# A change to a kernel

A Trainium2 kernel in Tile for eight cores. Each change is traced through the code before it is run; then its result is given, and at the end why.

## The inputs

From the reference program:

~~~python
D_MODEL = 2048
BATCH = 1
SEQ = 1024
DEPTH = 1
D_MIX = D_MODEL
POOL_WIDTH = D_MIX // 2
N_POOL_GROUPS = 4
POOL_GROUP_WIDTH = POOL_WIDTH // N_POOL_GROUPS
POOL_WINDOWS = (2, 4, 8, 16)
ATTN_WIDTH = D_MIX - POOL_WIDTH
HEAD_DIM = 128
N_HEADS = ATTN_WIDTH // HEAD_DIM
N_KV_HEADS = 2
HEAD_GROUP = N_HEADS // N_KV_HEADS
IDX_HEADS = 16
IDX_DIM = 64
TOPK_MAX = 256
ATTN_BLOCK = 128
N_BUCKETS = 32
MAX_DISTANCE = 128
N_GROUPS = 4
EXPERTS_PER_GROUP = 8
N_EXPERTS = N_GROUPS * EXPERTS_PER_GROUP
TOPK_EXPERTS = 2
D_EXPERT = D_MODEL // 4
MOE_BLOCK = 128
EPS = 1e-6
NEG_INF = -1e30
P_IN = (POOL_WIDTH + N_HEADS * HEAD_DIM + 2 * N_KV_HEADS * HEAD_DIM
        + IDX_HEADS * IDX_DIM + IDX_DIM + IDX_HEADS)
kernel_name = "hybrid_pool_dsa_hmoe_block"
_drawn_inputs = setup_float32
def setup_float32(seed: int = 0) -> dict:
    key = jax.random.key(0)
    ks = jax.random.split(key, 20)
    f32 = jnp.float32
    nrm = lambda k, shape, sc: jax.random.normal(k, shape, f32) * sc
    return {
        "x": nrm(ks[0], (BATCH, SEQ, D_MODEL), 1.0),
        "c": nrm(ks[1], (BATCH, D_MODEL), 1.0),
        "w_ada": nrm(ks[2], (DEPTH, D_MODEL, 6 * D_MODEL), 0.5 * D_MODEL ** -0.5),
        "b_ada": nrm(ks[3], (DEPTH, 6 * D_MODEL), 0.02),
        "g_mix": 1.0 + nrm(ks[4], (DEPTH, D_MODEL), 0.05),
        "w_in": nrm(ks[5], (DEPTH, D_MODEL, P_IN), D_MODEL ** -0.5),
        "w_pool": nrm(ks[6], (DEPTH, N_POOL_GROUPS, POOL_GROUP_WIDTH, POOL_GROUP_WIDTH), POOL_GROUP_WIDTH ** -0.5),
        "pool_scale": 1.0 + nrm(ks[7], (DEPTH, POOL_WIDTH), 0.1),
        "rel_bias": nrm(ks[8], (N_BUCKETS, N_HEADS), 0.5),
        "w_out": nrm(ks[9], (DEPTH, D_MIX, D_MODEL), D_MIX ** -0.5),
        "g_ffn": 1.0 + nrm(ks[10], (DEPTH, D_MODEL), 0.05),
        "w_group": nrm(ks[11], (DEPTH, D_MODEL, N_GROUPS), D_MODEL ** -0.5),
        "b_group": nrm(ks[12], (DEPTH, N_GROUPS), 0.01),
        "w_router": nrm(ks[13], (DEPTH, D_MODEL, N_EXPERTS), D_MODEL ** -0.5),
        "b_router": nrm(ks[14], (DEPTH, N_EXPERTS), 0.01),
        "w_gate": nrm(ks[15], (DEPTH, N_EXPERTS, D_MODEL, D_EXPERT), D_MODEL ** -0.5),
        "w_up": nrm(ks[16], (DEPTH, N_EXPERTS, D_MODEL, D_EXPERT), D_MODEL ** -0.5),
        "w_down": nrm(ks[17], (DEPTH, N_EXPERTS, D_EXPERT, D_MODEL), D_EXPERT ** -0.5),
        "g_final": 1.0 + nrm(ks[18], (D_MODEL,), 0.05),
    }
def setup_float32(seed=0):
    import zlib
    import numpy as np
    out = dict(_drawn_inputs(seed))
    spreads = {}
    factors = {'g_mix': 3.957, 'rel_bias': 4.409, 'g_ffn': 3.101, 'b_group': 8.0, 'b_router': 8.0}
    for name, (base, spread) in spreads.items():
        noise = np.random.default_rng([zlib.crc32(name.encode()), seed]).standard_normal(out[name].shape)
        drawn = base * np.exp(spread * noise) if base else spread * noise
        out[name] = __import__('jax').numpy.asarray(drawn.astype(out[name].dtype))
    for name, factor in factors.items():
        out[name] = (out[name] * factor).astype(out[name].dtype)
    return out
def setup_inputs():
    return {k: jnp.asarray(v).astype(jnp.bfloat16) for k, v in setup_float32(0).items()}
~~~

## The kernel

This version passes the check below. Parts that the changes do not touch are left out, as marked.

~~~python
import math
from contextlib import ExitStack
import numpy as np
import ml_dtypes
import concourse.bass as bass
from concourse import mybir
from concourse.kernels.custom_comms.mesh import (
    tile_mesh_allgather_device,
    tile_mesh_alltoall_device,
)
BF = mybir.dt.bfloat16
F32 = mybir.dt.float32
F16 = mybir.dt.float16
U32 = mybir.dt.uint32
I32 = mybir.dt.int32
ALU = mybir.AluOpType
ACT = mybir.ActivationFunctionType
X = mybir.AxisListType.X
bf16 = ml_dtypes.bfloat16
RG = [list(range(8))]
CORES = ("core_a", "core_b", "hbm")
EPS = 1e-6
NEG = -1e30
TOPK = 256
N_BISECT = 14
DBG = None
def input_shard_spec():
    return {
        "x": (None, CORES, None),
        "c": (None, CORES),
        "w_ada": (None, CORES, None),
        "w_gate": (None, CORES, None, None),
        "w_up": (None, CORES, None, None),
        "w_down": (None, CORES, None, None),
    }
def _bucket_onehot():
    d = np.maximum(1023 - np.arange(2048), 0)
    rf = np.maximum(d, 1).astype(np.float32)
    large = 16 + (np.log(rf / np.float32(16)) / np.float32(math.log(8.0)) * np.float32(16)).astype(np.int32)
    large = np.minimum(large, 31)
    b = np.where(d < 16, d, large)
    return (np.arange(32)[:, None] == b[None, :]).astype(bf16)
def _pool_tables():
    tab = np.zeros((8, 128, 4, 3, 128), np.float32)
    t = np.arange(128)
    for pid in range(8):
        for g, w in enumerate((2, 4, 8, 16)):
            cnt = np.minimum(128 * pid + t + 1, w).astype(np.float32)
            inv = (np.float32(1) / cnt).astype(np.float32)
            win = (t[:, None] <= t[None, :]) & (t[:, None] > t[None, :] - w)
            W = (win * inv[None, :] - np.eye(128, dtype=np.float32))[::-1]
            Wh = W.astype(bf16).astype(np.float32)
            tab[pid, :, g, 0] = Wh
            tab[pid, :, g, 1] = W - Wh
            if pid > 0:
                rel = -1 - np.arange(16)
                P = (rel[:, None] > t[None, :] - w) * inv[None, :]
                tab[pid, 16 * (pid - 1):16 * pid, g, 2] = P
    return tab.reshape(8, 128, 4 * 3 * 128).astype(bf16)
def kernel(tc, ins, outs):
    with tc.manual_schedule(engines={mybir.EngineType.PE, mybir.EngineType.SP}):
        emit(tc, ins, outs)
def emit(tc, ins, outs):
    nc = tc.nc
    V, S, PE, G, SP = nc.vector, nc.scalar, nc.tensor, nc.gpsimd, nc.sync
# ... lines 66 to 78 left out
    d_pid = nc.inline_tensor(pidt, name="k_pid")
    pid = nc.partition_id()
    def dbg(name, ap):
        if DBG is None:
            return
        t = nc.dram_tensor("dbg_" + name, list(ap.shape), ap.dtype)
        G.dma_start(out=t[:], in_=ap)
    def after(inst, *deps):
        for d in deps:
            tc.add_manual_dep(inst.ins, d.ins.name, mybir.DependencyInfo(
                mybir.DependencyClass.Sync, mybir.DependencyReason.DATA), reason="issue order")
        return inst
    with tc.sbuf_pool(name="w", bufs=5) as wp, tc.sbuf_pool(name="p", bufs=1) as pool, ExitStack() as late, \
            tc.psum_pool(name="ps", bufs=2) as psb, tc.psum_pool(name="ps2", bufs=4) as pss, \
            tc.tile_pool(name="dr", bufs=1, space=bass.MemoryType.DRAM) as dr:
        def T(shape, dt, name, bufs=1, tag=None):
            return pool.tile(shape, dt, name=name, tag=tag or name, bufs=bufs)
# ... lines 96 to 99 left out
        def A1(shape, dt, name, bufs=1, tag=None):
            return pool1.tile(shape, dt, name=name, tag=tag or name, bufs=bufs)
        def A(shape, dt, name, bufs=1, tag=None):
            return cur[0].tile(shape, dt, name=name, tag=tag or name, bufs=bufs)
        def f4k(shape, dt, name):
            return A1(shape, dt, name, bufs=4, tag="f4k")
        def W(name, second=False):
            return wpools[1 if second else 0].tile([128, 8192], BF, name=name, tag="w")
        def PB(name, shape=(128, 1024), dt=F32):
            return psb.tile(list(shape), dt, name=name, tag="big")
        def PS(name, shape=(128, 512), dt=F32):
            return pss.tile(list(shape), dt, name=name, tag="sm")
        stream = []
        def bulk(out, in_, *deps):
            d = SP.dma_start(out=out, in_=in_)
            if len(stream) >= 2:
                after(d, stream[-2])
            after(d, *deps)
            stream.append(d)
            return d
        def bulk2(out, in_, n, *deps, first=()):
            h = n // 4
            for i in range(4):
                bulk(out[:, i * h:(i + 1) * h], in_[:, i * h:(i + 1) * h], *(first if i == 0 else deps if i == 3 else ()))
        cT = T([128, 2], BF, "cT")
        S.dma_start(out=cT[:], in_=ins["c"][0].rearrange("(k p) -> p k", p=128), allow_slow_non_contiguous=True)
        xb = T([128, 2048], BF, "xb")
        xb_dma = SP.dma_start(out=xb[:], in_=ins["x"][0])
        pidc = T([128, 288], F32, "pidc")
        S.dma_start(out=pidc[:], in_=d_pid[bass.ds(pid, 1)].rearrange("o p f -> (o p) f"))
        identf, antif = pidc[:, 32:160], pidc[:, 160:288]
        bias_rows = T([128, 128], BF, "bias_rows")
        G.dma_start(out=bias_rows[0:96, :], in_=ins["b_ada"][0].rearrange("(r f) -> r f", f=128))
        G.dma_start(out=bias_rows[96:112, :], in_=ins["g_mix"][0].rearrange("(r f) -> r f", f=128))
        G.dma_start(out=bias_rows[112:128, :], in_=ins["g_ffn"][0].rearrange("(r f) -> r f", f=128))
        cb = T([128, 512], BF, "cb")
        S.dma_start(out=cb[:], in_=d_cbf[:])
        ident, J, triu_t, ones_t = (cb[:, i * 128:(i + 1) * 128] for i in range(4))
        wa = {}
        def load_ada(s, *deps):
            t = W(f"wada{s}")
            wv = t[:].rearrange("p (h k n) -> p h k n", h=2, k=2)
            src = ins["w_ada"][0].rearrange("(k p) n -> p k n", p=128)
            for h in range(4):
                c0 = s * 4096 + h * 1024
                bulk(wv[:, h // 2, :, (h % 2) * 1024:(h % 2 + 1) * 1024], src[:, :, c0:c0 + 1024], *(deps if h == 2 else ()))
            wa[s] = wv
        load_ada(0, xb_dma)
        def win_chunk(name, c0, n, *deps):
            t = W(name)
            v = t[:, 0:16 * n].rearrange("p (k n) -> p k n", k=16)
            bulk2(v, ins["w_in"][0].rearrange("(k p) n -> p k n", p=128)[:, :, c0:c0 + n], 16, *deps)
            return v
        cf = T([128, 2], F32, "cf")
        V.tensor_copy(out=cf[:], in_=cT[:])
        ce = T([128, 2], F32, "ce")
        V.tensor_scalar(out=ce[:], in0=cf[:], scalar1=-1.0, scalar2=80.0, op0=ALU.mult, op1=ALU.min)
        S.activation(out=ce[:], in_=ce[:], func=ACT.Exp)
        V.tensor_scalar(out=ce[:], in0=ce[:], scalar1=1.0, scalar2=None, op0=ALU.add)
        V.reciprocal(out=ce[:], in_=ce[:])
        sil = T([128, 2], F32, "sil")
        V.tensor_tensor(out=sil[:], in0=cf[:], in1=ce[:], op=ALU.mult)
        silb = T([128, 2, 2], BF, "silb")
        V.tensor_copy(out=silb[:, :, 0], in_=sil[:])
        V.tensor_tensor(out=silb[:, :, 1], in0=sil[:], in1=silb[:, :, 0], op=ALU.subtract)
        modT = T([128, 96], F32, "modT")
        def mod_section(slot0, nslots, mid=None):
            n = nslots * 32
            src = T([128, n], F32, f"mod_src{slot0}")
            for s in range(slot0, slot0 + nslots):
                ps = PB(f"ps_mod{s}", (128, 64))
                for ct in range(32):
                    for k in range(2):
                        PE.matmul(ps[:, 2 * ct:2 * ct + 2],
                                  lhsT=wa[s][:, ct // 16, k, (ct % 16) * 128:(ct % 16 + 1) * 128],
                                  rhs=silb[:, k, :], start=(k == 0), stop=(k == 1))
                last = V.tensor_reduce(out=src[:, (s - slot0) * 32:(s - slot0 + 1) * 32],
                                       in_=ps[:].rearrange("p (c two) -> p c two", two=2), axis=X, op=ALU.add)
                yield
            allp = A1([128, 8, n], F32, f"mod_all{slot0}", tag="mod_all")
            c0 = slot0 * 32
            tile_mesh_allgather_device(tc, allp[:], src[:], "R p f -> S p R f", replica_groups=RG, stream="mod")
            if mid is not None:
                mid()
            yield last
            V.tensor_reduce(out=modT[:, c0:c0 + n], in_=allp[:].rearrange("p r c -> p c r"), axis=X, op=ALU.add)
            V.tensor_tensor(out=modT[:, c0:c0 + n], in0=modT[:, c0:c0 + n], in1=bT[:, c0:c0 + n], op=ALU.add)
        def bias_columns():
            psT = PS("ps_bias", (128, 128), BF)
            PE.transpose(psT[:], bias_rows[:], ident)
            V.tensor_copy(out=bT[:], in_=psT[:])
        bT = T([128, 128], F32, "bT")
        def rsqrt(ss, name, steps=3):
            v = T([128, 1], F32, f"v_{name}")
            y = T([128, 1], F32, f"r_{name}")
            t = T([128, 1], F32, f"t_{name}")
            V.tensor_scalar(out=v[:], in0=ss, scalar1=1.0 / 2048, scalar2=EPS, op0=ALU.mult, op1=ALU.add)
            V.tensor_scalar(out=t[:].bitcast(I32), in0=v[:].bitcast(I32), scalar1=1, scalar2=None,
                            op0=ALU.logical_shift_right)
            V.tensor_scalar(out=y[:].bitcast(I32), in0=t[:].bitcast(I32), scalar1=-1.0, scalar2=float(0x5f3759df),
                            op0=ALU.mult, op1=ALU.add)
            V.tensor_scalar(out=v[:], in0=v[:], scalar1=-0.5, scalar2=None, op0=ALU.mult)
            for _ in range(steps):
                V.tensor_scalar(out=t[:], in0=y[:], scalar1=y[:], scalar2=v[:], op0=ALU.mult, op1=ALU.mult)
                V.scalar_tensor_tensor(out=y[:], in0=t[:], scalar=1.5, in1=y[:], op0=ALU.add, op1=ALU.mult)
            return y
        def warm(n):
            ps = PB("ps_warm", (128, 512))
            for i in range(n):
                PE.matmul(ps[:], lhsT=cb[:, 0:128], rhs=cb[:], start=(i == 0), stop=(i == n - 1))
        m0 = mod_section(0, 1, bias_columns)
        next(m0)
        mod0 = next(m0)
        xn_t = W("xn")
        xn = xn_t[:].bitcast(F32)[:, 0:2048]
        ss1 = T([128, 1], F32, "ss1")
        S.activation(out=xn, in_=xb[:], func=ACT.Square, accum_out=ss1[:])
        r1 = rsqrt(ss1[:], "1")
        for i in range(2):
            V.tensor_scalar(out=xn[:, i * 1024:(i + 1) * 1024], in0=xb[:, i * 1024:(i + 1) * 1024], scalar1=r1[:],
                            scalar2=None, op0=ALU.mult)
        hhi = A1([128, 16, 128], BF, "hhi")
        hlo = A1([128, 16, 128], BF, "hlo")
        xts = []
        for q in range(0, 16, 4):
            ps = PS(f"ps_h{q}")
            for j in range(4):
                PE.transpose(ps[:, j * 128:(j + 1) * 128], xn[:, (q + j) * 128:(q + j + 1) * 128], antif)
            xts.append(ps)
        warm(9)
        next(m0, None)
        sh1 = modT[:, 0:16]
        a1 = T([128, 16], F32, "a1")
        V.scalar_tensor_tensor(out=a1[:], in0=modT[:, 16:32], scalar=1.0, in1=bT[:, 96:112], op0=ALU.add, op1=ALU.mult)
        for q in range(0, 16, 4):
# ... lines 235 to 244 left out
            G.tensor_tensor(out=hlo[:, q:q + 4, :].rearrange("p a b -> p (a b)"), in0=hf, in1=hv, op=ALU.subtract)
        def proj_steps(ps, wv, n, act_t, cut=16, cs=slice(None)):
            order = [(t, k) for ks in (range(cut), range(cut, 16)) for t in act_t for k in ks]
            for i, (t, k) in enumerate(order):
                PE.matmul(ps[:, 0:n], lhsT=t[:, k, :], rhs=wv[:, k, cs], start=(i == 0), stop=(i == 31))
                yield
        def proj(wv, n, psname, act_t=(hhi, hlo)):
            ps = PS(psname)
            for _ in proj_steps(ps, wv, n, act_t):
                pass
            return ps
        d_win = ins["w_in"][0].rearrange("(k p) n -> p k n", p=128)
        wB_t = A1([128, 16, 80], BF, "winB", tag="oh")
        bulk(wB_t[:], d_win[:, :, 3584:3664])
# ... lines 259 to 265 left out
        for q in range(4):
            t = W(f"wout{q}")
            wv = t[:].rearrange("p (k n) -> p k n", k=16)
            bulk2(wv, ins["w_out"][0].rearrange("(k p) n -> p k n", p=128)[:, :, q * 512:(q + 1) * 512], 16)
            wouts.append(wv)
        zer = T([128, 512], BF, "zer")
        G.memset(zer[:], 0.0)
        d_T = []
        def zero_table(*deps):
            t = dr.tile([1152, 512], BF, name=f"d_T{len(d_T)}")
            bulk(t[:].rearrange("(a p) f -> p a f", p=128), zer[:].unsqueeze(1).to_broadcast([128, 9, 512]), *deps)
            d_T.append(t)
        for q in range(3):
            zero_table()
        psC0 = PS("psC0")
        c0_steps = proj_steps(psC0, wC[0], 512, (hhi, hlo))
        for _ in range(16):
# ... lines 283 to 286 left out
        S.copy(out=kif[:, 64:144], in_=psB[:, 0:80])
        wi = kif[:, 128:144]
        for _ in range(8):
# ... lines 290 to 293 left out
        S.copy(out=payi[:, 0:128], in_=psKi[:])
        V.tensor_tensor(out=payi[:, 128:256], in0=psKi[:], in1=payi[:, 0:128], op=ALU.subtract)
        kvi = A1([128, 8, 256], BF, "kvi", tag="kvi")
        tile_mesh_allgather_device(tc, kvi[:], payi[:], "R p f -> S p R f", replica_groups=RG, stream="kvi")
        for _ in c0_steps:
            pass
        oh = A1([32, 1152], BF, "oh", tag="oh")
        after(G.dma_start(out=oh[:], in_=d_oh[:, bass.ds(896 - 128 * pid, 1152)]), kif_i)
        relb = T([32, 8], BF, "relb")
        after(G.dma_start(out=relb[:], in_=ins["rel_bias"][:]), kif_i)
        poolw = A1([128, 4, 3, 128], BF, "poolw")
        after(G.dma_start(out=poolw[:].rearrange("p a b c -> p (a b c)"),
                          in_=d_pool[bass.ds(pid, 1)].rearrange("o p f -> (o p) f")), kif_i)
        wpool = A1([128, 4, 2, 256], BF, "wpool")
        after(G.dma_start(out=wpool[:], in_=ins["w_pool"][0].rearrange("g (k p) d -> p g k d", p=128)), kif_i)
        psc_r = T([8, 128], BF, "psc_r")
        after(G.dma_start(out=psc_r[:], in_=ins["pool_scale"][0].rearrange("(r f) -> r f", f=128)), kif_i)
        wr = T([128, 16, 36], BF, "wr")
        after(G.dma_start(out=wr[:, :, 0:4], in_=ins["w_group"][0].rearrange("(k p) n -> p k n", p=128),
                          allow_slow_non_contiguous=True), kif_i)
        after(G.dma_start(out=wr[:, :, 4:36], in_=ins["w_router"][0].rearrange("(k p) n -> p k n", p=128),
                          allow_slow_non_contiguous=True), kif_i)
        rbb = T([128, 36], BF, "rbb")
        after(G.dma_start(out=rbb[:, 0:4], in_=ins["b_group"][0:1, :].to_broadcast([128, 4])), kif_i)
        after(G.dma_start(out=rbb[:, 4:36], in_=ins["b_router"][0:1, :].to_broadcast([128, 32])), kif_i)
        qin = f4k([128, 16, 2, 64], BF, "qin")
        qiT = A1([128, 16, 128], BF, "qiT")
        def qi_evac(ps, half):
            pv = ps[:].rearrange("p (h d) -> p h d", h=8)
            S.copy(out=qin[:, half * 8:half * 8 + 8, 0, :], in_=pv)
            V.tensor_tensor(out=qin[:, half * 8:half * 8 + 8, 1, :], in0=pv,
                            in1=qin[:, half * 8:half * 8 + 8, 0, :], op=ALU.subtract)
        def qi_transposes(half):
            q = half * 8
            ps = PS(f"psqi{q}", (128, 1024), BF)
            for j in range(8):
                PE.transpose(ps[:, j * 128:(j + 1) * 128], qin[:, q + j].rearrange("p a b -> p (a b)"), ident)
            S.copy(out=qiT[:, q:q + 8, :].rearrange("p a b -> p (a b)"), in_=ps[:])
# ... lines 332 to 334 left out
        S.activation(out=awi[:], in_=wi, func=ACT.Abs)
        S.activation(out=swi[:], in_=wi, func=ACT.Sign)
# ... lines 337 to 342 left out
        def lo_of(dst, ps, hv, name):
            t = A1([128, 512], F32, name, tag="uf", bufs=2)
            S.copy(out=t[:], in_=ps)
            G.tensor_tensor(out=dst, in0=t[:], in1=hv, op=ALU.subtract)
# ... lines 347 to 401 left out
        d_g = dr.tile([8, 1152], BF, name="d_g")
        d_halo_s = dr.tile([16, 2048], BF, name="d_halo_s")
        d_halo = dr.tile([128, 2048], BF, name="d_halo")
        a2 = T([128, 16], F32, "a2")
        sh2 = modT[:, 48:64]
        d_gt = dr.tile([1, 2048], F32, name="d_gt")
# ... lines 408 to 410 left out
        def late_mod():
            V.scalar_tensor_tensor(out=a2[:], in0=modT[:, 64:80], scalar=1.0, in1=bT[:, 112:128], op0=ALU.add, op1=ALU.mult)
            psg = PS("ps_gt", (16, 128))
            PE.transpose(psg[:], modT[:, 32:48], identf)
            gtr = T([16, 128], F32, "gtr")
            V.tensor_copy(out=gtr[:], in_=psg[:])
            G.dma_start(out=d_gt[0].rearrange("(r f) -> r f", f=128), in_=gtr[:])
            wrf = f4k([128, 16, 36], F32, "wrf")
            V.tensor_tensor(out=wrf[:], in0=wr[:], in1=a2[:].unsqueeze(2).to_broadcast([128, 16, 36]), op=ALU.mult)
            S.copy(out=wrs[:, 0], in_=wrf[:])
            V.tensor_tensor(out=wrs[:, 1], in0=wrf[:], in1=wrs[:, 0], op=ALU.subtract)
            V.tensor_copy(out=g2b[:, 0], in_=modT[:, 80:96])
            V.tensor_tensor(out=g2b[:, 1], in0=modT[:, 80:96], in1=g2b[:, 0], op=ALU.subtract)
            shb = T([128, 2, 16], BF, "shb")
            V.tensor_copy(out=shb[:, 0], in_=sh2)
            V.tensor_tensor(out=shb[:, 1], in0=sh2, in1=shb[:, 0], op=ALU.subtract)
            psc_l = PS("ps_lgc", (128, 36))
            for i in range(2):
                for k in range(16):
                    PE.matmul(psc_l[:], lhsT=shb[:, i, k:k + 1].to_broadcast([128, 128]), rhs=wr[:, k, :],
                              start=(i == 0 and k == 0), stop=(i == 1 and k == 15))
            V.tensor_tensor(out=lgc[:], in0=psc_l[:], in1=rbb[:], op=ALU.add)
        def load_bias(h):
            t = A([128, 1024], BF, f"bnat{h}", tag="bnat", bufs=2)
            base = d_g[h:h + 1, 0:1]
            G.dma_start(out=t[:], in_=bass.AP(base.tensor, base.offset, [[1, 128], [1, 1024]]))
            return t
        m1 = mod_section(1, 2)
        filler = work()
        def fill(n):
            for _ in range(n):
                if next(filler, 0) == 0:
                    return False
            return True
        psC1 = PS("psC1")
        c1_steps = proj_steps(psC1, wC[1], 512, (hhi, hlo))
        for n, _ in enumerate(c1_steps):
# ... lines 448 to 471 left out
        M = A([128, 1024], BF, "M")
# ... lines 473 to 522 left out
        for _ in tk_steps:
# ... lines 524 to 530 left out
        V.tensor_copy(out=psc[:], in_=psP[:])
# ... lines 532 to 575 left out
        G.tensor_copy(out=ident16[:], in_=identf)
        def att_scores(h):
            g = h // 4
            bnat = load_bias(h)
            bm = A([128, 1024], BF, f"bm{h}", tag="bm", bufs=2)
            (V if h < 2 else G).tensor_tensor(out=bm[:], in0=bnat[:], in1=M[:], op=ALU.add)
            ps = PB(f"ps_s{h}")
            kh, kl = [], []
            for b in range(2):
                kh.append(kvt[:, 4 * b:4 * b + 4, g * 256:g * 256 + 128])
                kl.append(kvt[:, 4 * b:4 * b + 4, g * 256 + 128:g * 256 + 256])
            o = [ps[:, b * 512:(b + 1) * 512] for b in range(2)]
            for b in range(2):
                PE.matmul(o[b], lhsT=qhi[:, h, :], rhs=kh[b], start=True, stop=False)
                PE.matmul(o[b], lhsT=qhi[:, h, :], rhs=kl[b], start=False, stop=False)
                PE.matmul(o[b], lhsT=qlo[:, h, :], rhs=kh[b], start=False, stop=True)
            nm = T([128, 1], F32, f"nm{h}", tag="nm", bufs=2)
            V.tensor_tensor_reduce(out=ps[:], in0=ps[:], in1=bm[:], scale=-1.0, scalar=3e38, op0=ALU.add, op1=ALU.min,
                                   accum_out=nm[:])
            P = A([128, 1024], F16, f"P{h}", tag="P", bufs=2)
            sm = T([128, 1], F32, f"sm{h}", tag="smx", bufs=2)
            S.activation(out=P[:], in_=ps[:], func=ACT.Exp, scale=-1.0, bias=nm[:], accum_out=sm[:])
            V.reciprocal(out=sm[:], in_=sm[:])
            return P, sm
        def att_pt(h, P):
            pt = PS(f"pt{h}", (128, 1024), F16)
            for j in range(8):
                PE.transpose(pt[:, j * 128:(j + 1) * 128], P[:, j * 128:(j + 1) * 128], ident16[:])
            ph = A([128, 8, 128], F16, f"ph{h}", tag="ph", bufs=2)
            phf = ph[:].rearrange("p a b -> p (a b)")
            S.copy(out=phf[:, 0:384], in_=pt[:, 0:384])
            V.tensor_copy(out=phf[:, 384:1024], in_=pt[:, 384:1024])
            return ph
        def att_pv(h, ph, sm):
            g = h // 4
            po = PS(f"po{h}", (128, 128))
            for j in range(8):
                for i in range(2):
                    PE.matmul(po[:], lhsT=ph[:, j, :], rhs=kvt[:, j, 512 + i * 256 + g * 128:640 + i * 256 + g * 128],
                              start=(j == 0 and i == 0), stop=(j == 7 and i == 1))
            V.tensor_scalar(out=of[:, h * 128:(h + 1) * 128], in0=po[:], scalar1=sm[:], scalar2=None, op0=ALU.mult)
        def o_transpose(q):
            ps = PS(f"ps_oT{q}")
            for j in range(4):
                PE.transpose(ps[:, j * 128:(j + 1) * 128], of[:, (q + j) * 128:(q + j + 1) * 128], antif)
            hv = mixh[:, 8 + q:12 + q, :].rearrange("p a b -> p (a b)")
            S.copy(out=hv, in_=ps[:])
            V.tensor_tensor(out=mixl[:, 8 + q:12 + q, :].rearrange("p a b -> p (a b)"), in0=ps[:], in1=hv,
                            op=ALU.subtract)
        Ps, phs = {0: att_scores(0), 1: att_scores(1)}, {}
        pool_windows()
        phs[0] = att_pt(0, Ps[0][0])
        Ps[2] = att_scores(2)
        att_pv(0, phs[0], Ps[0][1])
        phs[1] = att_pt(1, Ps[1][0])
        pool_project()
        next(m1, None)
        late_mod()
        ph1.close()
        wpools.append(late.enter_context(tc.sbuf_pool(name="w2", bufs=3, side="right", reuse_waits="tile")))
        def load_expert(e, *deps):
            tg, tu, td = (W(f"{n}{e}", e == 0) for n in ("wg", "wu", "wd"))
            wg = tg[:].rearrange("p (k n) -> p k n", k=16)
            wu = tu[:].rearrange("p (k n) -> p k n", k=16)
            wd = td[:].rearrange("p (k n) -> p k n", k=4)
            bulk2(wg, ins["w_gate"][0, e].rearrange("(k p) n -> p k n", p=128), 16, first=deps)
            bulk2(wu, ins["w_up"][0, e].rearrange("(k p) n -> p k n", p=128), 16)
            bulk2(wd, ins["w_down"][0, e].rearrange("(k p) n -> p k n", p=128), 4)
            return wg, wu, wd
        wexp = {0: load_expert(0)}
        for h in range(3, 8):
            Ps[h] = att_scores(h)
            att_pv(h - 2, phs[h - 2], Ps[h - 2][1])
            phs[h - 1] = att_pt(h - 1, Ps[h - 1][0])
            if h == 6:
                o_transpose(0)
        att_pv(6, phs[6], Ps[6][1])
        phs[7] = att_pt(7, Ps[7][0])
        att_pv(7, phs[7], Ps[7][1])
        dbg("of", of[:])
        ph2.close()
        cur[0] = late.enter_context(tc.sbuf_pool(name="pb", bufs=1, reuse_waits="tile"))
        gt1b = A([128, 2048], F32, "gt1b", tag="gtb")
        G.dma_start(out=gt1b[:], in_=d_gt[0:1, :].to_broadcast([128, 2048]))
        x1 = A([128, 2048], F32, "x1")
        x1b = A([128, 2048], BF, "x1b")
        ss2 = T([128, 5], F32, "ss2")
        d_xn = dr.tile([1024, 2048], BF, name="d_xn")
        wexp[1] = load_expert(1)
        nmm = [0]
        psr = PS("psr", (128, 36))
        def x1_transposes(k0, n):
            pt = PS(f"ps_x1T{k0}")
            c = slice(0, n * 128)
            for j in range(n):
                PE.transpose(pt[:, j * 128:(j + 1) * 128], x1[:, (k0 + j) * 128:(k0 + j + 1) * 128], identf)
            th = A([128, 4, 128], BF, f"th{k0}", tag="th", bufs=2)
            tl = A([128, 4, 128], BF, f"tl{k0}", tag="tl", bufs=2)
            thf = th[:].rearrange("p a b -> p (a b)")
            S.copy(out=thf[:, c], in_=pt[:, c])
            V.tensor_tensor(out=tl[:].rearrange("p a b -> p (a b)")[:, c], in0=pt[:, c], in1=thf[:, c], op=ALU.subtract)
            return th, tl
        def router_mm(k0, n, tt):
            th, tl = tt
            for l_, w_ in ((th, 0), (th, 1), (tl, 0)):
                for j in range(n):
                    PE.matmul(psr[:], lhsT=l_[:, j, :], rhs=wrs[:, w_, k0 + j, :], start=(nmm[0] == 0),
                              stop=(nmm[0] == 47))
                    nmm[0] += 1
        def residual(ps, c0, n, i):
            cs = slice(c0, c0 + n)
            V.tensor_tensor(out=x1[:, cs], in0=ps[:, 0:n], in1=gt1b[:, cs], op=ALU.mult)
            V.tensor_tensor(out=x1[:, cs], in0=x1[:, cs], in1=xb[:, cs], op=ALU.add)
            sq = A([128, 512], BF, f"sq{i}", tag="y", bufs=4)
            S.activation(out=sq[:, 0:n], in_=x1[:, cs], func=ACT.Square, accum_out=ss2[:, i:i + 1])
        pieces = [(0, 0, 512), (1, 0, 512), (2, 0, 512), (3, 0, 256), (3, 256, 256)]
        prev = None
        for i, (q, o, n) in enumerate(pieces):
            c0 = q * 512 + o
            ps = PS(f"ps_wo{i}")
            for m, _ in enumerate(proj_steps(ps, wouts[q], n, (mixh, mixl), 12 if i == 0 else 16, slice(o, o + n))):
                if i == 0 and m == 8:
                    o_transpose(4)
                if i and m == (12 if n == 512 else 14):
                    tt = x1_transposes(*prev)
                if i and m == (24 if n == 512 else 30):
                    router_mm(*prev, tt)
            residual(ps, c0, n, i)
            prev = (c0 // 128, n // 128)
            if o + n == 512:
                cs = slice(q * 512, (q + 1) * 512)
                if q < 3:
                    G.tensor_copy(out=x1b[:, cs], in_=x1[:, cs])
                else:
                    G.tensor_copy(out=x1b[:, c0 - o:c0], in_=x1[:, c0 - o:c0])
                    S.copy(out=x1b[:, c0:c0 + n], in_=x1[:, c0:c0 + n])
                tile_mesh_allgather_device(tc, d_xn[:, cs], x1b[:, cs], "R p c -> S (R p) c", replica_groups=RG,
                                           stream=f"xn{q}")
        dbg("x1", x1[:])
        router_mm(*prev, x1_transposes(*prev))
        gt2b = A([128, 2048], F32, "gt2b", tag="gtb")
        for q in range(4):
            ps = PS(f"ps_gt2{q}")
            for j in range(4):
                for i in range(2):
                    PE.matmul(ps[:, j * 128:(j + 1) * 128],
                              lhsT=g2b[:, i, 4 * q + j:4 * q + j + 1].to_broadcast([128, 128]), rhs=ident,
                              start=(i == 0), stop=(i == 1))
            S.copy(out=gt2b[:, q * 512:(q + 1) * 512], in_=ps[:])
        sst = T([128, 1], F32, "sst")
        V.tensor_reduce(out=sst[:], in_=ss2[:], axis=X, op=ALU.add)
        r2 = rsqrt(sst[:], "2", 2)
        lg = T([128, 36], F32, "lg")
        V.scalar_tensor_tensor(out=lg[:], in0=psr[:], scalar=r2[:], in1=lgc[:], op0=ALU.mult, op1=ALU.add)
        gm = T([128, 1], F32, "gm")
        V.tensor_reduce(out=gm[:], in_=lg[:, 0:4], axis=X, op=ALU.max, negate=True)
        ohn = T([128, 4], F32, "ohn")
        V.tensor_scalar(out=ohn[:], in0=lg[:, 0:4], scalar1=gm[:], scalar2=0.0, op0=ALU.add, op1=ALU.is_lt)
        elm = T([128, 4, 8], F32, "elm")
        V.scalar_tensor_tensor(out=elm[:], in0=ohn[:].unsqueeze(2).to_broadcast([128, 4, 8]), scalar=NEG,
                               in1=lg[:, 4:36].rearrange("p (g e) -> p g e", g=4), op0=ALU.mult, op1=ALU.add)
        elmf = elm[:].rearrange("p g e -> p (g e)")
        e_top = T([128, 8], F32, "e_top")
        V.max(out=e_top[:], in_=elmf)
        sel = T([128, 32], BF, "sel")
        V.tensor_scalar(out=sel[:], in0=elmf, scalar1=e_top[:, 1:2], scalar2=None, op0=ALU.is_ge)
        scan = [T([128, 12, 4], BF, f"scan{i}") for i in range(4)]
        for t in scan:
            G.memset(t[:, 0:4, :], 0.0)
        msk = scan[0][:, 4:12, :]
        tile_mesh_alltoall_device(tc, msk, sel[:].rearrange("p (a b) -> p a b", a=8), replica_groups=RG, stream="sel")
        nm1 = T([128, 1], F32, "nm1")
        nm1_i = V.tensor_scalar(out=nm1[:], in0=e_top[:, 0:1], scalar1=-1.0, scalar2=None, op0=ALU.mult)
        gex = T([128, 4], F32, "gex")
        pg = T([128, 1], F32, "pg")
        S.activation(out=gex[:], in_=lg[:, 0:4], func=ACT.Exp, bias=gm[:], accum_out=pg[:])
        ge_e = T([128, 32], F32, "ge_e")
        e2 = T([128, 1], F32, "e2")
        S.activation(out=e2[:], in_=e_top[:, 1:2], func=ACT.Exp, bias=nm1[:])
        S.activation(out=ge_e[:], in_=elmf, func=ACT.Exp, bias=nm1[:])
        V.tensor_scalar(out=e2[:], in0=e2[:], scalar1=1.0, scalar2=pg[:], op0=ALU.add, op1=ALU.mult)
        V.reciprocal(out=e2[:], in_=e2[:])
        gates = T([128, 8, 5], F32, "gates")
        V.tensor_copy(out=gates[:, :, 4:5], in_=r2[:].unsqueeze(1).to_broadcast([128, 8, 1]))
        V.scalar_tensor_tensor(out=gates[:, :, 0:4], in0=ge_e[:].rearrange("p (a b) -> p a b", a=8), scalar=e2[:],
                               in1=sel[:].rearrange("p (a b) -> p a b", a=8), op0=ALU.mult, op1=ALU.mult)
        gall5 = T([128, 8, 5], F32, "gall5")
        tile_mesh_alltoall_device(tc, gall5[:], gates[:], replica_groups=RG, stream="gates")
        gall = gall5[:, :, 0:4]
        prow = pidc[:, 1:2]
        slot_i = T([128, 128], I32, "slot_i")
        G.iota(slot_i[:], pattern=[[1, 128]], base=1, channel_multiplier=0)
        slotf = T([128, 128], BF, "slotf")
        G.tensor_copy(out=slotf[:], in_=slot_i[:])
        info = T([128, 8, 4, 6], BF, "info")
        for b in range(8):
            G.memset(info[:, b, :, 1], float(128 * b))
        G.tensor_copy(out=info[:, :, :, 0], in_=prow.unsqueeze(2).to_broadcast([128, 8, 4]))
        for i in range(3):
# ... lines 775 to 777 left out
        mskf = msk.rearrange("p a b -> p (a b)")
        PE.matmul(psd[:], lhsT=triu_t, rhs=mskf, start=True, stop=False)
        PE.matmul(psd[:], lhsT=ones_t, rhs=scan[3][:, 4:12, :].rearrange("p a b -> p (a b)"), start=False, stop=True)
        pos = T([128, 8, 4], BF, "pos")
        posf = pos[:].rearrange("p a b -> p (a b)")
        V.scalar_tensor_tensor(out=posf, in0=psd[:], scalar=1.0, in1=mskf, op0=ALU.add, op1=ALU.mult)
        G.tensor_copy(out=info[:, :, :, 2], in_=gall)
        G.tensor_tensor(out=info[:, :, :, 3], in0=gall, in1=info[:, :, :, 2], op=ALU.subtract)
        for e in range(4):
            G.tensor_copy(out=info[:, :, e, 4:5], in_=gall5[:, :, 4:5])
            G.tensor_tensor(out=info[:, :, e, 5:6], in0=gall5[:, :, 4:5], in1=info[:, :, e, 4:5], op=ALU.subtract)
        def dispatch(e, *deps):
            oneh = A([128, 8, 128], BF, f"oneh{e}", tag="oneh", bufs=2)
            after(V.tensor_tensor(out=oneh[:], in0=slotf[:].unsqueeze(1).to_broadcast([128, 8, 128]),
                                  in1=pos[:, :, e:e + 1].to_broadcast([128, 8, 128]), op=ALU.is_equal), *deps)
            ps = PS(f"ps_inf{e}", (128, 6))
            for c in (slice(0, 2), slice(2, 6)):
                for b in range(8):
                    PE.matmul(ps[:, c], lhsT=oneh[:, b, :], rhs=info[:, b, e, c], start=(b == 0), stop=(b == 7))
                if c.start == 0:
                    tokf = T([128, 1], F32, f"tokf{e}", tag="tokf", bufs=4)
                    V.tensor_reduce(out=tokf[:], in_=ps[:, 0:2], axis=X, op=ALU.add)
                    tok_u = T([128, 1], U32, f"toku{e}", tag="toku", bufs=4)
                    V.tensor_copy(out=tok_u[:], in_=tokf[:])
                    xg = A([128, 2048], BF, f"xg{e}", tag="xg", bufs=2)
                    gi = G.indirect_dma_start(out=xg[:], out_offset=None, in_=d_xn[:],
                                              in_offset=bass.IndirectOffsetOnAxis(ap=tok_u[:, 0:1], axis=0))
            inf = T([128, 2], F32, f"inf{e}", tag="inf", bufs=4)
            V.tensor_reduce(out=inf[:], in_=ps[:, 2:6].rearrange("p (a two) -> p a two", two=2), axis=X, op=ALU.add)
            gat, rst = inf[:, 0:1], inf[:, 1:2]
            emp = T([128, 1], F32, f"emp{e}", tag="emp", bufs=2)
            V.tensor_scalar(out=emp[:], in0=gat, scalar1=0.0, scalar2=None, op0=ALU.is_equal)
            dst = T([128, 1], F32, f"dst{e}", tag="dst", bufs=2)
            V.scalar_tensor_tensor(out=dst[:], in0=prow, scalar=1024.0, in1=emp[:], op0=ALU.add, op1=ALU.mult)
            dst_u = T([128, 1], U32, f"dstu{e}", tag="dstu", bufs=4)
            V.tensor_tensor(out=dst_u[:], in0=dst[:], in1=tokf[:], op=ALU.add)
            return xg, dst_u, gat, rst, gi
        def gather(e, d):
            xg, rst = d[0], d[3]
            V.tensor_scalar(out=xg[:], in0=xg[:], scalar1=rst, scalar2=None, op0=ALU.mult)
            ht = A([128, 16, 128], BF, f"ht{e}", tag="ht", bufs=2)
            for q in range(0, 16, 8):
                ps = PS(f"ps_xg{e}_{q}", (128, 1024), BF)
                for j in range(8):
                    PE.transpose(ps[:, j * 128:(j + 1) * 128], xg[:, (q + j) * 128:(q + j + 1) * 128], ident)
                for j in range(8):
                    k = q + j
                    o, i_ = ht[:, k, :], ps[:, j * 128:(j + 1) * 128]
                    if j % 2:
                        S.activation(out=o, in_=i_, func=ACT.Identity, scale=a2[:, k:k + 1], bias=sh2[:, k:k + 1])
                    else:
                        V.tensor_scalar(out=o, in0=i_, scalar1=a2[:, k:k + 1], scalar2=sh2[:, k:k + 1],
                                        op0=ALU.mult, op1=ALU.add)
            return ht
        def gate_up(e, ht, wts):
            pg_, pu = PS(f"ps_g{e}"), PS(f"ps_u{e}")
            order = [(f, k) for f in range(4) for k in range(16)]
            first = [(f, k) for k in range(16) for f in range(4)]
            for ps, w in ((pg_, wts[0]), (pu, wts[1])):
                for i, (f, k) in enumerate(first if e == 0 and ps is pg_ else order):
                    PE.matmul(ps[:, f * 128:(f + 1) * 128], lhsT=w[:, k, f * 128:(f + 1) * 128],
                              rhs=ht[:, k, :], start=(i == 0), stop=(i == 63))
            sg = A([128, 512], F32, f"sg{e}", tag="sg", bufs=1)
            S.activation(out=sg[:], in_=pg_[:], func=ACT.Silu)
            at = A([128, 4, 128], BF, f"at{e}", tag="at", bufs=2)
            V.tensor_tensor(out=at[:].rearrange("p a b -> p (a b)"), in0=pu[:], in1=sg[:], op=ALU.mult)
            return at
        def down(e, at, wd, dst_u, gat):
            for q in range(4):
                y = A([128, 512], BF, f"y{e}_{q}", tag="y", bufs=4)
                ps = PB(f"ps_y{e}_{q}", (128, 512))
                for f in range(4):
                    PE.matmul(ps[:], lhsT=at[:, f, :], rhs=wd[:, f, q * 512:(q + 1) * 512],
                              start=(f == 0), stop=(f == 3))
                V.scalar_tensor_tensor(out=y[:], in0=ps[:], scalar=gat, in1=gt2b[:, q * 512:(q + 1) * 512], op0=ALU.mult,
                                       op1=ALU.mult)
                G.indirect_dma_start(out=d_T[q][:], out_offset=bass.IndirectOffsetOnAxis(ap=dst_u[:, 0:1], axis=0),
                                     in_=y[:], in_offset=None, compute_op=ALU.add)
        disp = {0: dispatch(0)}
        hts = {0: gather(0, disp[0])}
        disp[1] = dispatch(1, disp[0][4])
        zero_table(disp[0][4])
        wexp[2] = load_expert(2)
        wexp[3] = load_expert(3)
        for e in range(4):
            at = gate_up(e, hts[e], wexp[e])
            if e + 1 < 4:
                hts[e + 1] = gather(e + 1, disp[e + 1])
            if e + 2 < 4:
                disp[e + 2] = dispatch(e + 2)
            down(e, at, wexp[e][2], disp[e][1], disp[e][2])
        x2 = x1
        ss3 = T([128, 4], F32, "ss3")
        gfb = A([128, 2048], BF, "gfb", tag="xg", bufs=2)
        G.dma_start(out=gfb[:], in_=ins["g_final"][:].unsqueeze(0).to_broadcast([128, 2048]))
        for q in range(4):
            if q % 2 == 0:
                t = W(f"recv{q}")
            rv = t[:, (q % 2) * 4096:(q % 2 + 1) * 4096].rearrange("p (r f) -> p r f", r=8)
            cs = slice(q * 512, (q + 1) * 512)
            tile_mesh_alltoall_device(tc, rv, d_T[q][0:1024, :], "R (S t) d -> S t R d", replica_groups=RG, stream=f"c{q}")
            ps = PS(f"ps_c{q}")
            for b in range(8):
                PE.matmul(ps[:], lhsT=ident, rhs=rv[:, b, :], start=(b == 0), stop=(b == 7))
            V.tensor_tensor(out=x2[:, cs], in0=ps[:], in1=x1[:, cs], op=ALU.add)
            sq = A([128, 512], BF, f"sq3{q}", tag="y", bufs=4)
            S.activation(out=sq[:], in_=x2[:, cs], func=ACT.Square, accum_out=ss3[:, q:q + 1])
        sst3 = T([128, 1], F32, "sst3")
        V.tensor_reduce(out=sst3[:], in_=ss3[:], axis=X, op=ALU.add)
        r3 = rsqrt(sst3[:], "3", 2)
        fin = x1b
        for q in range(4):
            cs = slice(q * 512, (q + 1) * 512)
            if q % 2 == 0:
                t = W(f"og{q}")
            V.scalar_tensor_tensor(out=fin[:, cs], in0=x2[:, cs], scalar=r3[:], in1=gfb[:, cs], op0=ALU.mult,
                                   op1=ALU.mult)
            tv = t[:, (q % 2) * 4096:(q % 2 + 1) * 4096].rearrange("p (r f) -> p r f", r=8)
            tile_mesh_allgather_device(tc, tv, fin[:, cs], "R p f -> S p R f", replica_groups=RG, stream=f"o{q}")
            SP.dma_start(out=outs[0][0].rearrange("(r p) f -> p r f", p=128)[:, :, cs], in_=tv)
~~~

## The check

Each version is built for the chip and then run in the instruction-level simulator with its race detector on. The run must end, and the outputs must be finite and agree with the reference within bounds. A version can fail by a data race, a semaphore race, a deadlock, NaN or inf, wrong values, a read of memory that it has not written, or a refusal by the build. The simulator fills memory that was never written with NaN and refuses most reads of bytes that still belong to an earlier tile. Tile gives a tile its slot at its first write; tiles of one tag take their slots in the order in which the code first writes them, while other ready work may be reordered; a deadlock over slots is found when the kernel is built.

## Change 1, to the kernel above

~~~diff
--- before.py
+++ after.py
@@ -4,6 +4,11 @@
 import ml_dtypes
 import concourse.bass as bass
 from concourse import mybir
+from concourse.libnrt import (
+    PhysicalAddress,
+    get_dma_mask_from_physical,
+    logical_to_physical_core_id,
+)
 from concourse.kernels.custom_comms.mesh import (
     tile_mesh_allgather_device,
     tile_mesh_alltoall_device,
@@ -189,19 +194,13 @@
             PE.transpose(psT[:], bias_rows[:], ident)
             V.tensor_copy(out=bT[:], in_=psT[:])
         bT = T([128, 128], F32, "bT")
-        def rsqrt(ss, name, steps=3):
+        mhalf = T([128, 1], F32, "mhalf")
+        G.memset(mhalf[:], -0.5)
+        def rsqrt(ss, name):
             v = T([128, 1], F32, f"v_{name}")
             y = T([128, 1], F32, f"r_{name}")
-            t = T([128, 1], F32, f"t_{name}")
-            V.tensor_scalar(out=v[:], in0=ss, scalar1=1.0 / 2048, scalar2=EPS, op0=ALU.mult, op1=ALU.add)
-            V.tensor_scalar(out=t[:].bitcast(I32), in0=v[:].bitcast(I32), scalar1=1, scalar2=None,
-                            op0=ALU.logical_shift_right)
-            V.tensor_scalar(out=y[:].bitcast(I32), in0=t[:].bitcast(I32), scalar1=-1.0, scalar2=float(0x5f3759df),
-                            op0=ALU.mult, op1=ALU.add)
-            V.tensor_scalar(out=v[:], in0=v[:], scalar1=-0.5, scalar2=None, op0=ALU.mult)
-            for _ in range(steps):
-                V.tensor_scalar(out=t[:], in0=y[:], scalar1=y[:], scalar2=v[:], op0=ALU.mult, op1=ALU.mult)
-                V.scalar_tensor_tensor(out=y[:], in0=t[:], scalar=1.5, in1=y[:], op0=ALU.add, op1=ALU.mult)
+            G.tensor_scalar(out=v[:], in0=ss, scalar1=1.0 / 2048, scalar2=EPS, op0=ALU.mult, op1=ALU.add)
+            G.tensor_tensor(out=y[:], in0=v[:], in1=mhalf[:], op=ALU.pow)
             return y
         def warm(n):
             ps = PB("ps_warm", (128, 512))
@@ -633,16 +632,15 @@
         late_mod()
         ph1.close()
         wpools.append(late.enter_context(tc.sbuf_pool(name="w2", bufs=3, side="right", reuse_waits="tile")))
-        def load_expert(e, *deps):
-            tg, tu, td = (W(f"{n}{e}", e == 0) for n in ("wg", "wu", "wd"))
-            wg = tg[:].rearrange("p (k n) -> p k n", k=16)
-            wu = tu[:].rearrange("p (k n) -> p k n", k=16)
-            wd = td[:].rearrange("p (k n) -> p k n", k=4)
-            bulk2(wg, ins["w_gate"][0, e].rearrange("(k p) n -> p k n", p=128), 16, first=deps)
-            bulk2(wu, ins["w_up"][0, e].rearrange("(k p) n -> p k n", p=128), 16)
-            bulk2(wd, ins["w_down"][0, e].rearrange("(k p) n -> p k n", p=128), 4)
-            return wg, wu, wd
-        wexp = {0: load_expert(0)}
+        wx = {}
+        def load_w(name, e, second, *deps):
+            t = W(f"{name}{e}", second)
+            n = 4 if name == "w_down" else 16
+            v = t[:].rearrange("p (k n) -> p k n", k=n)
+            bulk2(v, ins[name][0, e].rearrange("(k p) n -> p k n", p=128), n, first=deps)
+            wx[name, e] = v
+        for name in ("w_gate", "w_up", "w_down"):
+            load_w(name, 0, True)
         for h in range(3, 8):
             Ps[h] = att_scores(h)
             att_pv(h - 2, phs[h - 2], Ps[h - 2][1])
@@ -661,7 +659,9 @@
         x1b = A([128, 2048], BF, "x1b")
         ss2 = T([128, 5], F32, "ss2")
         d_xn = dr.tile([1024, 2048], BF, name="d_xn")
-        wexp[1] = load_expert(1)
+        load_w("w_gate", 1, False)
+        load_w("w_up", 1, False)
+        load_w("w_gate", 2, False)
         nmm = [0]
         psr = PS("psr", (128, 36))
         def x1_transposes(k0, n):
@@ -724,7 +724,7 @@
             S.copy(out=gt2b[:, q * 512:(q + 1) * 512], in_=ps[:])
         sst = T([128, 1], F32, "sst")
         V.tensor_reduce(out=sst[:], in_=ss2[:], axis=X, op=ALU.add)
-        r2 = rsqrt(sst[:], "2", 2)
+        r2 = rsqrt(sst[:], "2")
         lg = T([128, 36], F32, "lg")
         V.scalar_tensor_tensor(out=lg[:], in0=psr[:], scalar=r2[:], in1=lgc[:], op0=ALU.mult, op1=ALU.add)
         gm = T([128, 1], F32, "gm")
@@ -829,69 +829,91 @@
                         V.tensor_scalar(out=o, in0=i_, scalar1=a2[:, k:k + 1], scalar2=sh2[:, k:k + 1],
                                         op0=ALU.mult, op1=ALU.add)
             return ht
-        def gate_up(e, ht, wts):
+        def gate_up(e, ht):
             pg_, pu = PS(f"ps_g{e}"), PS(f"ps_u{e}")
             order = [(f, k) for f in range(4) for k in range(16)]
             first = [(f, k) for k in range(16) for f in range(4)]
-            for ps, w in ((pg_, wts[0]), (pu, wts[1])):
+            for ps, w in ((pg_, wx["w_gate", e]), (pu, wx["w_up", e])):
                 for i, (f, k) in enumerate(first if e == 0 and ps is pg_ else order):
                     PE.matmul(ps[:, f * 128:(f + 1) * 128], lhsT=w[:, k, f * 128:(f + 1) * 128],
                               rhs=ht[:, k, :], start=(i == 0), stop=(i == 63))
             sg = A([128, 512], F32, f"sg{e}", tag="sg", bufs=1)
             S.activation(out=sg[:], in_=pg_[:], func=ACT.Silu)
-            at = A([128, 4, 128], BF, f"at{e}", tag="at", bufs=2)
+            at = A([128, 4, 128], BF, f"at{e}", tag="at", bufs=3)
             V.tensor_tensor(out=at[:].rearrange("p a b -> p (a b)"), in0=pu[:], in1=sg[:], op=ALU.mult)
             return at
-        def down(e, at, wd, dst_u, gat):
-            for q in range(4):
-                y = A([128, 512], BF, f"y{e}_{q}", tag="y", bufs=4)
-                ps = PB(f"ps_y{e}_{q}", (128, 512))
-                for f in range(4):
-                    PE.matmul(ps[:], lhsT=at[:, f, :], rhs=wd[:, f, q * 512:(q + 1) * 512],
-                              start=(f == 0), stop=(f == 3))
-                V.scalar_tensor_tensor(out=y[:], in0=ps[:], scalar=gat, in1=gt2b[:, q * 512:(q + 1) * 512], op0=ALU.mult,
-                                       op1=ALU.mult)
-                G.indirect_dma_start(out=d_T[q][:], out_offset=bass.IndirectOffsetOnAxis(ap=dst_u[:, 0:1], axis=0),
-                                     in_=y[:], in_offset=None, compute_op=ALU.add)
+        def down(e, q):
+            wd, (_, dst_u, gat, _, _) = wx["w_down", e], disp[e]
+            y = A([128, 512], BF, f"y{e}_{q}", tag="y", bufs=4)
+            ps = PB(f"ps_y{e}_{q}", (128, 512))
+            for f in range(4):
+                PE.matmul(ps[:], lhsT=ats[e][:, f, :], rhs=wd[:, f, q * 512:(q + 1) * 512], start=(f == 0), stop=(f == 3))
+            V.scalar_tensor_tensor(out=y[:], in0=ps[:], scalar=gat, in1=gt2b[:, q * 512:(q + 1) * 512], op0=ALU.mult,
+                                   op1=ALU.mult)
+            G.indirect_dma_start(out=d_T[q][:], out_offset=bass.IndirectOffsetOnAxis(ap=dst_u[:, 0:1], axis=0),
+                                 in_=y[:], in_offset=None, compute_op=ALU.add)
         disp = {0: dispatch(0)}
         hts = {0: gather(0, disp[0])}
         disp[1] = dispatch(1, disp[0][4])
         zero_table(disp[0][4])
-        wexp[2] = load_expert(2)
-        wexp[3] = load_expert(3)
+        for name, x, second in (("w_up", 2, False), ("w_down", 1, False), ("w_gate", 3, True), ("w_up", 3, True),
+                                ("w_down", 2, False), ("w_down", 3, False)):
+            load_w(name, x, second)
+        ats = {}
         for e in range(4):
-            at = gate_up(e, hts[e], wexp[e])
+            ats[e] = gate_up(e, hts[e])
             if e + 1 < 4:
                 hts[e + 1] = gather(e + 1, disp[e + 1])
             if e + 2 < 4:
                 disp[e + 2] = dispatch(e + 2)
-            down(e, at, wexp[e][2], disp[e][1], disp[e][2])
+            if e == 0:
+                for q in range(4):
+                    down(0, q)
         x2 = x1
         ss3 = T([128, 4], F32, "ss3")
         gfb = A([128, 2048], BF, "gfb", tag="xg", bufs=2)
         G.dma_start(out=gfb[:], in_=ins["g_final"][:].unsqueeze(0).to_broadcast([128, 2048]))
+        rvs = []
         for q in range(4):
+            for e in range(1, 4):
+                down(e, q)
             if q % 2 == 0:
                 t = W(f"recv{q}")
             rv = t[:, (q % 2) * 4096:(q % 2 + 1) * 4096].rearrange("p (r f) -> p r f", r=8)
+            tile_mesh_alltoall_device(tc, rv, d_T[q][0:1024, :], "R (S t) d -> S t R d", replica_groups=RG, stream=f"c{q}")
+            rvs.append(rv)
+        for q in range(4):
             cs = slice(q * 512, (q + 1) * 512)
-            tile_mesh_alltoall_device(tc, rv, d_T[q][0:1024, :], "R (S t) d -> S t R d", replica_groups=RG, stream=f"c{q}")
             ps = PS(f"ps_c{q}")
             for b in range(8):
-                PE.matmul(ps[:], lhsT=ident, rhs=rv[:, b, :], start=(b == 0), stop=(b == 7))
+                PE.matmul(ps[:], lhsT=ident, rhs=rvs[q][:, b, :], start=(b == 0), stop=(b == 7))
             V.tensor_tensor(out=x2[:, cs], in0=ps[:], in1=x1[:, cs], op=ALU.add)
             sq = A([128, 512], BF, f"sq3{q}", tag="y", bufs=4)
             S.activation(out=sq[:], in_=x2[:, cs], func=ACT.Square, accum_out=ss3[:, q:q + 1])
         sst3 = T([128, 1], F32, "sst3")
         V.tensor_reduce(out=sst3[:], in_=ss3[:], axis=X, op=ALU.add)
-        r3 = rsqrt(sst3[:], "3", 2)
+        r3 = rsqrt(sst3[:], "3")
         fin = x1b
+        every = []
+        for q in range(4):
+            if q % 2 == 0:
+                t = W(f"og{q}")
+            every.append(t[:, (q % 2) * 4096:(q % 2 + 1) * 4096].rearrange("p (r f) -> p r f", r=8))
         for q in range(4):
             cs = slice(q * 512, (q + 1) * 512)
-            if q % 2 == 0:
-                t = W(f"og{q}")
-            V.scalar_tensor_tensor(out=fin[:, cs], in0=x2[:, cs], scalar=r3[:], in1=gfb[:, cs], op0=ALU.mult,
-                                   op1=ALU.mult)
-            tv = t[:, (q % 2) * 4096:(q % 2 + 1) * 4096].rearrange("p (r f) -> p r f", r=8)
-            tile_mesh_allgather_device(tc, tv, fin[:, cs], "R p f -> S p R f", replica_groups=RG, stream=f"o{q}")
-            SP.dma_start(out=outs[0][0].rearrange("(r p) f -> p r f", p=128)[:, :, cs], in_=tv)
+            V.scalar_tensor_tensor(out=fin[:, cs], in0=x2[:, cs], scalar=r3[:], in1=gfb[:, cs], op0=ALU.mult, op1=ALU.mult)
+        with tc.collective(replica_groups=RG, shared_outs=every, sems=4, stream="out") as cc:
+            for arm in tc.SwitchCoreId([mybir.EngineType.Pool]):
+                rank = arm.logical % 8
+                phys = [logical_to_physical_core_id(arm.logical - rank + r, arm.node_id_4, trn_type="TRN2") for r in range(8)]
+                to = PhysicalAddress.from_phys(phys[0])
+                for q in range(4):
+                    cc.remote_dma(every[q][:, rank, :], fin[:, q * 512:(q + 1) * 512], remote_sem=cc.sems[q],
+                                  pid=to.pnc, routing_id=to.rid,
+                                  dma_engine_mask=get_dma_mask_from_physical(phys[rank], phys[0]))
+                if rank == 0:
+                    inc = sum(get_dma_mask_from_physical(p, phys[0]).bit_count() for p in phys)
+                    for q in range(4):
+                        cc.wait_inc(cc.sems[q], inc, acquire=[every[q]])
+        for q in range(4):
+            SP.dma_start(out=outs[0][0].rearrange("(r p) f -> p r f", p=128)[:, :, q * 512:(q + 1) * 512], in_=every[q])
~~~

### Trace

1. The hunks, in order.
- Imports: three `libnrt` names for physical core addresses.
- `rsqrt`: the bit trick and the Newton steps on `V` become two `G` instructions, with a new [128, 1] constant `mhalf`; tile `t_*` goes.
- `load_expert` becomes `load_w`: single weight tiles, with a new order over pool `w` (5 slots) and `w2` (3 slots).
- Before the output projection: `w_gate1`, `w_up1`, `w_gate2` load, instead of all of expert 1.
- Calls of `rsqrt` lose the step count.
- `gate_up` reads `wx`; tag `at` goes from 2 to 3 buffers; `down` handles one `(e, q)`.
- Downs of experts 1 to 3 move behind all `gate_up`s, q outermost; the four all-to-alls come before the four sums.
- The final four all-gathers become one hand-written collective with four semaphores, every rank sending to `phys[0]`; the output stores follow it.

2. `rsqrt` on `G`. `v = ss/2048 + EPS`, then `y = v ** -0.5`. Are all operands legal? `ss1`, `sst`, `sst3`, `v`, `mhalf` and `y` come from `T`, which is SBUF, so the Trainium skill's ban on GpSimd touching PSUM is met. `mhalf` is written by `G.memset(mhalf[:], -0.5)` before the first call. Shapes agree at [128, 1], F32. The base is a mean of squares plus 1e-6, so it is positive. The memset and the power both use the same partition on the same core, and Tile adds the dependency. The skill does not say whether GpSimd's `pow` is encoded; no printed line contradicts it. The value is more exact than two Newton steps.

3. Slots of `w`. Four hold `wout0..3`; call the fifth slot a. First writes in SP order: `w_gate1` to a, `w_up1` to wout0's slot, `w_gate2` to wout1's, `w_up2` to wout2's, `w_down1` to wout3's. Each wout is released by the projection pieces on PE. The old code also put three loads at this place (wg1, wu1, wd1), so the wait before the projection has the same depth.

4. Next trips. `w2` holds `w_gate0`, `w_up0`, `w_down0`. `w_gate3` and `w_up3` go to the first two, free after `gate_up(0)`. `w_down2` takes a, free after `gate_up(1)`; `w_down3` takes `w_up1`'s slot, also free then. Can SP block something that PE needs first? `gate_up(0)` needs expert 0 only. `gate_up(1)` needs `w_gate1` and `w_up1`, which stand earlier on SP. `gate_up(2)` needs `w_gate2` and `w_up2`, issued before any load that waits for `gate_up(0)`. `gate_up(3)` needs the two loads that wait only for `gate_up(0)`. No cycle.

5. Last trips. `recv0` takes `w_gate2`'s slot and `recv2` takes `w_up2`'s, both free after `gate_up(2)`. `og0` takes `w_down1`'s slot, free after `down(1, 3)`, and `og2` takes `w_down2`'s, free after `down(2, 3)`. All these downs stand before the sums on PE. The order closes without a wait on a later tile.

6. Lifetimes in the delayed downs. `ats`: 1, 2 and 3 live together; `ats[3]` needs the slot of `ats[0]`, released by `down(0, q)` in trip e = 0. Three buffers are enough. `inf` and `dstu` have four buffers for four experts, so `gat` and `dst_u` survive. `gfb` takes the `xg` slot of expert 2, last read in `gather(2, ...)`. Tag `y` rotates over 4; each tile is freed by its scatter. `ps_y` rotates over two PSUM tiles, each evacuated by `V`. The `at` tag grows by 1024 bytes; the total cannot be formed.

7. Scatter-adds. For each q the order is expert 0, then 1, 2, 3 into `d_T[q]`; the all-to-all `c{q}` is emitted after all four. The Trainium skill warns that two accumulating DMAs on the same bytes lose an addition unless the second waits for the first's semaphore. Accesses to one DRAM tile are tracked by Tile, and the zero fill of `d_T[3]` is emitted before `down(0, 3)`. The sums read `rvs[q]`, one half tile each: q = 0, 1 in `recv0`, q = 2, 3 in `recv2`. Nothing is reused early.

8. The final collective on rank 0. Each sender writes `every[q][:, rank, :]`, a [128, 512] row of the receiver's tile, and uses `remote_sem=cc.sems[q]`. Rank 0 sums the bit counts of all eight engine masks to `phys[0]`, its own included, and waits for the full sum on each of four separate semaphores. Could q = 1 increments satisfy q = 0's wait? No, `cc.sems[q]` differs per q. The full count covers all senders, which is what the skill asks of a DMA semaphore. `acquire=[every[q]]` orders the store after the wait. Whether `tc.collective` signals readiness of `og0` to the senders is not in a printed line; `shared_outs=every` declares the buffers for it.

9. The final collective on ranks 1 to 7. `to = PhysicalAddress.from_phys(phys[0])` is the same for each arm, so no remote DMA lands in the `every` tiles of ranks 1 to 7. The wait and the acquire stand under `if rank == 0:`. Who then writes `every` there? `og0` and `og2` have no other writer: the removed `tile_mesh_allgather_device(tc, tv, fin[:, cs], ...)` was the one that filled them on every rank.

10. Is the read on those ranks also conditional? No: the last lines are `for q in range(4):` and `SP.dma_start(out=outs[0][0]..., in_=every[q])`, outside the switch. On rank 3, for q = 0, this DMA reads 128 x 8 x 512 bf16 from a slot whose last bytes came from the `w_down1` load. The tile declared for it received none of its own bytes. That is a read of another tile's data on seven of eight ranks, on every schedule. A declaration through `shared_outs` may give the tile its slot, but supplies no bytes.

11. Could this still end well? If the bytes are accepted as shared outputs of the collective and only rank 0's output is compared, rank 0's values are complete and right. The `if rank == 0:` is written with that intent. Against that stands the check's rule that most reads of bytes that still belong to an earlier tile are refused, and it applies to a DMA on any rank.

12. Weighing. Slots, the order on SP and PE, and the accumulations close. The fault that stands is the unconditional output store on ranks 1 to 7, whose source was never received; it is met at the last instructions. A refusal of that read is the likely first failure, ahead of wrong outputs on those ranks. The forecast is a stale read, with doubt left over how the collective marks its shared outputs.

Verdict before the run: it reads memory that it has not written, or goes out of bounds (chance of passing: 42 in 100).

### Result

The version read memory that it had not written, or went out of bounds.

~~~text
concourse.bass_interp.WorkerFailure: Worker process crashed during simulation: 2 (exit code 1), 3 (exit code 1), 4 (exit code 1), 5 (exit code 1), 6 (exit code 1), 7 (exit code 1)
Worker 2 raised RuntimeError: Attempt to read data for sbuf tensor og0_3283 (id: 299) accessed memory that's potentially conflicting with
- w_down1_2297 (line 112, id: 240)
(The other workers' errors are in this exception's `raised`, and on stderr.)
~~~

## Trying a fix

Steps 9 and 10 found it: `og0_3283` (id 299) is read over `w_down1_2297` (id 240), the slot of step 5. Workers 2 to 7 are listed; worker 1 is not. A repair must fill `every` on all ranks, since every rank stores its output.

~~~diff
--- before.py
+++ after.py
@@ -907,13 +907,13 @@
                 rank = arm.logical % 8
                 phys = [logical_to_physical_core_id(arm.logical - rank + r, arm.node_id_4, trn_type="TRN2") for r in range(8)]
-                to = PhysicalAddress.from_phys(phys[0])
                 for q in range(4):
-                    cc.remote_dma(every[q][:, rank, :], fin[:, q * 512:(q + 1) * 512], remote_sem=cc.sems[q],
-                                  pid=to.pnc, routing_id=to.rid,
-                                  dma_engine_mask=get_dma_mask_from_physical(phys[rank], phys[0]))
-                if rank == 0:
-                    inc = sum(get_dma_mask_from_physical(p, phys[0]).bit_count() for p in phys)
-                    for q in range(4):
-                        cc.wait_inc(cc.sems[q], inc, acquire=[every[q]])
+                    for r in range(8):
+                        to = PhysicalAddress.from_phys(phys[r])
+                        cc.remote_dma(every[q][:, rank, :], fin[:, q * 512:(q + 1) * 512], remote_sem=cc.sems[q],
+                                      pid=to.pnc, routing_id=to.rid,
+                                      dma_engine_mask=get_dma_mask_from_physical(phys[rank], phys[r]))
+                inc = sum(get_dma_mask_from_physical(p, phys[rank]).bit_count() for p in phys)
+                for q in range(4):
+                    cc.wait_inc(cc.sems[q], inc, acquire=[every[q]])
         for q in range(4):
             SP.dma_start(out=outs[0][0].rearrange("(r p) f -> p r f", p=128)[:, :, q * 512:(q + 1) * 512], in_=every[q])
~~~

Each rank now receives all eight rows of each quarter and announces the bits of the eight masks towards itself, so its unconditional stores wait for bytes sent to its own tile. Each arm grows from 4 remote DMAs to 32, with no new tile or semaphore. The risk is a route or count that holds only towards rank 0, a limit on the sends, or a fault elsewhere in the change that the crash hid. A pass is likelier than not. Chance of passing: 72 in 100.

The patched version passed the check.

The pass shows that filling `every` on each core that reads it is enough, in the simulator; it was not run on a chip. The patch cures the fault. It gives up the single receiver: each rank now sends to eight cores instead of one. "A repair must fill `every` on all ranks" is too strong: keeping the stores off ranks 1 to 7 would also remove the read.

## Why change 1 failed

The deciding rule comes from the check: the simulator refuses most reads of bytes that still belong to an earlier tile, and it refused this one. `wait_inc` supplies none; by default it declares a count that later accesses of the acquired buffers on that core wait for. Before the change the all-gather into `tv` on every core protected the same unconditional store.

On a chip, not run, ranks 1 to 7 would copy old weight bytes into their `outs`. Whether anything uses those outputs is not printed, so harm is unclear.

The trace in hindsight. Steps 9 and 10 decided it, and step 5 had given the slot that the message names.

Step 2, "more exact than two Newton steps": no printed line supports this, and the first call, for `r1`, ran three steps by default. The pass shows only that the results stay within the bounds.

Step 4, "loads that wait only for `gate_up(0)`": `after(d, stream[-2])` also chains them to earlier transfers, and SP issues them after `w_up2` and `w_down1`. The conclusion of no cycle holds.

Step 8, rank 0 "waits for the full sum": `wait_inc` executes nothing by default; later accesses of the acquired buffers wait.

Step 10's seven ranks follow from the code, while the message lists six workers. The doubt over `shared_outs` is settled: it does not make the read legal. The patched version keeps `pow` and the hand-written collective, so those doubts close in the simulator. Whether rank 0's output alone would satisfy the check, as step 11 asks, its run does not show, since all ranks are filled. Step 3's fifth slot rested on left-out lines.

To carry over. When an all-gather is replaced by sends to one core, check every later read of the destination on the other cores, and whether it stands inside the receiving core's branch.
